# A change to a kernel

A Trainium2 kernel in raw Bass. Each change is traced through the code before it is run; then its result is given, and at the end why.

## The inputs

From the reference program:

~~~python
D_MODEL = 1024
BATCH = 1
SEQ = 512
DEPTH = 1
D_MIX = D_MODEL
D_HGRN = D_MIX // 2
HGRN_HEAD_DIM = 128
HGRN_HEADS = D_HGRN // HGRN_HEAD_DIM
HGRN_CHUNK = 64
D_ATTN = D_MIX - D_HGRN
ATTN_HEAD_DIM = 64
ATTN_HEADS = D_ATTN // ATTN_HEAD_DIM
DILATED_PATTERNS = ((128, 1), (512, 4), (2048, 16))
D_IN_PROJ = 4 * D_HGRN + 3 * D_ATTN
N_EXPERTS = 32
TOP_K = 4
D_EXPERT = D_MODEL
SWIGLU_ALPHA = 1.702
SWIGLU_LIMIT = 7.0
MOE_BLOCK = 128
NORM_EPS = 1e-6
kernel_name = 'hymba_hgrn2_dilated_moe_block'
_drawn_inputs = setup_inputs
def setup_inputs(seed: int = 0) -> dict:
    key = jax.random.key(seed)
    ks = jax.random.split(key, 16)
    f32 = jnp.float32
    nrm = lambda k, shape, scale: jax.random.normal(k, shape, f32) * scale
    return {
        'x': jax.random.normal(ks[0], (BATCH, SEQ, D_MODEL), f32),
        'norm1_g': 1.0 + nrm(ks[1], (DEPTH, D_MODEL), 0.02),
        'w_in': nrm(ks[2], (DEPTH, D_MODEL, D_IN_PROJ), D_MODEL ** -0.5),
        'hgrn_lb_logits': nrm(ks[3], (DEPTH + 1, D_HGRN), 0.5),
        'hgrn_norm_g': 1.0 + nrm(ks[4], (DEPTH, D_HGRN), 0.02),
        'attn_norm_g': 1.0 + nrm(ks[5], (DEPTH, D_ATTN), 0.02),
        'w_out': nrm(ks[6], (DEPTH, D_MIX, D_MODEL), D_MIX ** -0.5),
        'norm2_g': 1.0 + nrm(ks[7], (DEPTH, D_MODEL), 0.02),
        'router_w': nrm(ks[8], (DEPTH, D_MODEL, N_EXPERTS), D_MODEL ** -0.5),
        'router_b': nrm(ks[9], (DEPTH, N_EXPERTS), 0.01),
        'w_up': nrm(ks[10], (DEPTH, N_EXPERTS, D_MODEL, 2 * D_EXPERT), D_MODEL ** -0.5),
        'b_up': nrm(ks[11], (DEPTH, N_EXPERTS, 2 * D_EXPERT), 0.01),
        'w_down': nrm(ks[12], (DEPTH, N_EXPERTS, D_EXPERT, D_MODEL), D_EXPERT ** -0.5),
        'b_down': nrm(ks[13], (DEPTH, N_EXPERTS, D_MODEL), 0.01),
        'final_norm_g': 1.0 + nrm(ks[14], (D_MODEL,), 0.02),
    }
def setup_inputs(seed=0):
    import zlib
    import numpy as np
    out = dict(_drawn_inputs(seed))
    spreads = {}
    factors = {'hgrn_norm_g': 3.163, 'b_up': 8.0, 'b_down': 8.0, 'final_norm_g': 2.872}
    for name, (base, spread) in spreads.items():
        noise = np.random.default_rng([zlib.crc32(name.encode()), seed]).standard_normal(out[name].shape)
        drawn = base * np.exp(spread * noise) if base else spread * noise
        out[name] = __import__('jax').numpy.asarray(drawn.astype(out[name].dtype))
    for name, factor in factors.items():
        out[name] = (out[name] * factor).astype(out[name].dtype)
    return out
~~~

## The kernel

This version passes the check below. Parts that the changes do not touch are left out, as marked.

~~~python
import math
from contextlib import ExitStack
import numpy as np
import concourse.bass as bass
from concourse import mybir
F32 = mybir.dt.float32
F32R = mybir.dt.float32r
BF16 = mybir.dt.bfloat16
I32 = mybir.dt.int32
ALU = mybir.AluOpType
ACT = mybir.ActivationFunctionType
AX = mybir.AxisListType
P = 128
SEQ = 512
TT = SEQ // P
D = 1024
DK = D // P
HALF = D // 2
# ... lines 19 to 22 left out
NCH = SEQ // CH
NE = 32
TOPK = 4
NF = 2 * D
EPS = 1e-6
# ... lines 28 to 31 left out
MAXX = 24
TURNS = ((0, 2), (2, 6), (6, MAXX))
NEG = -1e30
RAW = 18
UPC = DK
DNC = DK // 2
NC = UPC + DNC
LARGES = (NE - 4) // 2
STEP = P // 4
BIG, LESS = 3, 2
BLK = BIG * STEP
BIAS_ROWS = 3 * NE
QUARTER = D // 4
PEELED = 28
AFTER = PEELED
OVER_PAIR = 3
# ... lines 48 to 52 left out
def shape_constants():
    p = np.arange(P)[:, None]
    f = np.arange(P)[None, :]
    cols = {}
# ... lines 57 to 61 left out
    for delta in range(TT - 1, -1, -1):
        d = P * delta + p - f
        count = np.zeros((P, P))
# ... lines 65 to 80 left out
    at, where = 0, {}
# ... lines 82 to 85 left out
def hybrid_moe_block(nc, x, norm1_g, w_in, lb_logits, hgrn_g, attn_g, w_out, norm2_g, router_w,
# ... lines 87 to 89 left out
    w_up, b_up, w_down, b_down = w_up[0], b_up[0], w_down[0], b_down[0]
# ... lines 91 to 93 left out
    with ctx:
        sems = {}
        def S(name):
            if name not in sems:
                sems[name] = ctx.enter_context(nc.semaphore(name))
            return sems[name]
        top = [16512]
        def at(name, shape, dt=F32):
            size = int(np.prod(shape[1:])) * (2 if dt is BF16 else 4)
            t = nc.alloc_sbuf_tensor_at(name, shape, dt, offset=top[0])
            top[0] += -(-size // 32) * 32
            return t
# ... lines 106 to 117 left out
        slot_tok = at("slot_tokens", [P, BIG, NE + 2])
        gate_t = at("gate_t", [P, BIG, NE + 2])
        block_off = at("block_off", [P, MAXX])
        small = at("small", [P, 336])
        CNT = at("counts_i", [P, 2 * MAXX + 8], I32)
        rb_rows = at("rb_rows", [P, NE])
        shared = top[0]
        def over(name, shape, offset, dt=F32):
            return nc.alloc_sbuf_tensor_at(name, shape, dt, offset=offset)
        X = at("x_rows", [P, TT, D])
# ... lines 128 to 185 left out
        LG = over("router_work", [P, 8, TT * NE], oa0)
        assert v0 + 32768 <= oa0 and oa0 + 8192 <= hg0
        assert top[0] <= hg0 + 49152
        pair_at = [hg0, hg0 + 16384, hg0 + 32768, ht0, fk0 + 16384, v0, wb0 + 16384, fk0, wb0]
        pair_raw = [over(f"w_raw_pair{n}", [P, 2 * NF], pair_at[n]) for n in range(RAW // 2)]
        raw = [pair_raw[n // 2][:, n % 2 * NF:(n % 2 + 1) * NF] for n in range(RAW)]
        assert fk0 + 24576 == g0 and g0 + 8192 == v0
        xg0 = v0 + 16384
        XG = over("gathered", [P, D], xg0)
        XQ = over("gathered_quarters", [P, BIG, QUARTER], xg0)
        xq = over("x_slots_turned", [P, BIG, DK, STEP], xg0 + 4096)
        xs = over("x_slots", [P, DK, BLK], xg0 + 4096)
        LN = over("lin", [P, BIG * 256], xg0 + 7168)
        GL = over("glu", [P, BIG, 256], xg0 + 7168)
# ... lines 200 to 208 stand in the diff
        SEL = at("slot_sel", [P, TT, P])
        SEL1 = at("slot_sel_next", [P, TT, P])
        BSU = at("bias_sel_up", [BIAS_ROWS, STEP], BF16)
        ID = at("expert_ids", [P, NE + 2], I32)
        ES = at("bias_row_at", [P, NE + 1])
        cut_row = at("cut_row", [P, NE])
# ... lines 215 to 220 stand in the diff
        TW = over("turn_work", [P, TOPK, TT, NE], oa0 + 4096)
        TP = over("turn_pos_work", [P, TOPK, TT, NE], oa0 + 6144)
        TA = over("turn_sel", [P, TOPK, TT, BLK], oa0)
# ... lines 224 to 226 left out
        TB = over("turn_vals", [P, TOPK, TT, NE, 2], spent)
        tokens = over("token_numbers", [P, SEQ], spent)
        SELT = [over(f"token_sel{g}", [P, SEQ], (spent + 2048, sel0, sel0 + 2048)[g], F32R) for g in range(BIG)]
# ... lines 230 to 241 stand in the diff
        den, rden = small[:, 56:72], small[:, 72:88]
        ss2, r2 = small[:, 328:336].rearrange("p (t n) -> p t n", n=2), small[:, 92:96]
        mean2 = small[:, 88:92]
# ... lines 245 to 247 left out
        rtmp = small[:, 192:224]
# ... lines 249 to 251 left out
        warm = small[:, 280:284]
# ... lines 253 to 268 left out
        def scored_in(h):
            pair, tiles = ((h + 2) // 2, (2, 3)) if h % 2 == 0 else ((h + 3) // 2, (0, 1))
# ... lines 271 to 289 left out
        for i in range(TT):
            before = [("h2T", i - 1, n) for n in range(2) if i]
# ... lines 292 to 303 left out
        def bank(*name):
# ... lines 305 to 325 left out
        Tflat = PS[:, 6:8, :].rearrange("p b f -> p (b f)")
        Uflat = PS[:, 0:BIG, :].rearrange("p b (m f t two) -> p (b m) t f two", m=2, t=4, two=2)
        Yflat = PS[:, 3:5, :].rearrange("p b f -> p (b f)")
# ... lines 329 to 335 stand in the diff
        xs_ready = S("xs_ready")
        sel_ready, idxg_ready = S("sel_ready"), S("idxg_ready")
        slot_ready = S("slot_ready")
# ... lines 339 to 341 left out
        a_ready, a_turned = S("a_ready"), S("a_turned")
        y_high, y_low, token_sel, moved, added = S("y_high"), S("y_low"), S("token_sel"), S("moved"), S("added")
        order_ready, ids_ready = S("order_ready"), S("ids_ready")
        class Chunks:
            def __init__(self, reg, mul, off):
                self.reg, self.mul, self.off = reg, mul, off
            def count(self, n, extra=0):
                return self.reg * self.mul + (self.off + n + extra)
            def slot(self, n):
                return (self.off + n) % RAW
            def landed(self, n):
                return self.reg * (self.mul // RAW * 16) + ((self.off + n) // RAW + 1) * 16
            def reused(self, n):
                return self.off + n >= RAW
            def left(self, n):
                return self.count(n, 2 - RAW)
        class FurtherChunks(Chunks):
            def slot(self, n):
                return 2 * OVER_PAIR + n
            def landed(self, n):
                return self.reg * 16 + (self.off // RAW + 1) * 16
            def left(self, n):
                return self.count(n, 2 - NC)
        CHUNKS = [("up", c) for c in range(UPC)] + [("down", c) for c in range(DNC)]
        def step_chunks(p):
            return Chunks(0, 0, UPC + NC * (p - 1))
        def over_chunks(j):
            return FurtherChunks(j, NC, NC * NE)
        FIRST, SECOND, END = Chunks(0, 0, 0), step_chunks(1), step_chunks(NE)
        assert OVER_PAIR * 2 >= NC * NE % RAW
        def groups(p):
            return BIG if p < 2 or (p % 2 == 1 and p < NE - 1) else LESS
        class Place:
# ... lines 375 to 387 stand in the diff
            return row[:, k:k + (P - 1) * DK + 1:DK]
        def quarter(j):
            return slice(j * STEP, (j + 1) * STEP)
        block = ctx.enter_context(nc.Block())
        @block.sync
        def _(sp):
            xv = x.rearrange("(t p) d -> p t d", p=P)
            for i in range(TT):
                sp.dma_start(X[:, i, :], xv[:, i, :]).then_inc(S(f"x_in{i}"), 16)
# ... lines 397 to 402 left out
            for c in range(4 * len(GORDER)):
                if c == 2:
                    sp.dma_start(C[:, 2 * P:], consts[:, 2 * P:CW]).then_inc(S("c_rest"), 16)
                    sp.dma_start(rb_rows[:, :], router_b.to_broadcast([P, NE])).then_inc(S("rb_in"), 16)
                    sp.wait_ge(S("zero_rows"), 1)
                    sp.dma_start(normed_dram[SEQ:SEQ + P, :], ZR[:, :]).then_inc(S("zeros_out"), 16)
                if c == 6:
                    for n in range(3):
                        sp.dma_start(bias_raw[n * NE:(n + 1) * NE, :], b_up).then_inc(S("bias_in"), 16)
                    for j in range(4):
                        sp.dma_start(bias_down[quarter(j), :], b_down[:, j * QUARTER:(j + 1) * QUARTER]).then_inc(S("bias_down_in"), 16)
# ... lines 414 to 427 left out
            def load_pair(q, n, m, e):
                kind, c = CHUNKS[n]
                if q.reused(m):
                    sp.wait_ge(chunk_used, q.left(m))
                if kind == "up":
                    src = w_up[bass.ds(e, 1), c * P:(c + 2) * P, :].rearrange("e (p t) n -> p (e t n)", t=2)
                else:
                    src = w_down[bass.ds(e, 1), 2 * c * P:2 * (c + 2) * P, :].rearrange("e (p t) n -> p (e t n)", t=4)
                sp.dma_start(pair_raw[q.slot(m) // 2][:, :], src).then_inc(raw_landed[q.slot(m) // 2], 16)
# ... lines 437 to 445 left out
            sp.dma_start(G2[:, :], norm2_g.to_broadcast([P, D])).then_inc(S("g2_in"), 16)
# ... lines 447 to 461 left out
            load_pair(SECOND, 10, 10, 0)
            def expert_at(n):
                return sp.value_load(ID[0:1, bass.ds(n, 1)], min_val=0, max_val=NE - 1)
# ... lines 465 to 490 stand in the diff
            pool.memset(warm[:, 0:1], 1.0).then_inc(S("warm"), 1)
            pool.memset(ZR[:, :], 0.0).then_inc(S("zero_rows"), 1)
            for h in range(HH):
                pool.wait_ge(S("g_high"), h + 1)
                pool.tensor_tensor(GLo[:, h, :], G[:, h, :], GH[:, h, :].bitcast(F32), ALU.subtract).then_inc(S("g_low"), 1)
            for m in range(4):
                n, k = m // 2, m % 2 * 2
                pool.wait_ge(S("w_hgrn_high"), m + 1)
                pool.tensor_tensor(WOL[:, 0, n, k:k + 2, :], Wb[:, 0, n, k:k + 2, :], WGH[:, n, k:k + 2, :].bitcast(F32),
                                   ALU.subtract).then_inc(S("w_hgrn_low"), 1)
            for m in range(4):
                n, k = m // 2, m % 2 * 2
                pool.wait_ge(S("w_out_high"), m + 1)
                pool.tensor_tensor(WOL[:, 1, n, k:k + 2, :], Wb[:, 1, n, k:k + 2, :], WOH[:, n, k:k + 2, :].bitcast(F32),
                                   ALU.subtract).then_inc(S("w_out_low"), 1)
            def gather(g, col):
                pool.sem_inc(S("rows_wanted"), 1)
                pool.tensor_copy(IDXG[0:BLK, 0:1], row_t[0:BLK, bass.ds(col, 1)]).then_inc(idxg_ready, 1)
                pool.wait_ge(idxg_ready, g + 1)
                pool.sem_inc(S("gathers_begun"), 1)
                pool.indirect_dma_start(XG[:, :], None, normed_dram, bass.IndirectOffsetOnAxis(IDXG[:, 0:1], 0),
                                        bounds_check=None, oob_is_err=False).then_inc(gathered, 16)
            def gather_quarters(p):
# ... lines 514 to 518 left out
                pool.sem_inc(S("rows_wanted"), 1)
# ... lines 520 to 522 left out
                pool.sem_inc(S("gathers_begun"), 1)
                for g in range(groups(p)):
                    pool.indirect_dma_start(XQ[:, g, :], None, normed_dram.rearrange("r (j f) -> (r j) f", j=4),
                                            bass.IndirectOffsetOnAxis(IDXQ[:, g:g + 1], 0),
                                            bounds_check=4 * SEQ - 1, oob_is_err=False).then_inc(gathered, 16)
            def expert_at(n):
                return pool.value_load(ID[0:1, bass.ds(n, 1)], min_val=0, max_val=NE - 1)
# ... lines 530 to 533 left out
            pool.sem_inc(idxg_ready, 2)
            pool.indirect_dma_start(XG[:, :], None, normed_dram, bass.IndirectOffsetOnAxis(IDXG[:, 0:1], 0),
                                    bounds_check=None, oob_is_err=False).then_inc(gathered, 16)
            pool.wait_ge(S("quarter_rows"), 1)
            pool.wait_ge(ids_ready, 1)
            for p in range(2, NE):
# ... lines 540 to 545 stand in the diff
                        pool.wait_ge(slot_ready, j + 1)
                        pool.wait_ge(gathered, (j + rows_before(NE - 1)) * 16)
                        gather(j + 2, 0)
        def root(act, r, mean):
            act.activation(r, mean, ACT.Sqrt).then_inc(S("root"), 1)
        def hgrn_exps(act, h):
# ... lines 552 to 558 left out
            act.activation(KE[:, b, :], DD[:, :], ACT.Exp, scale=-1.0).then_inc(S("exps"), 1)
# ... lines 560 to 563 left out
        def _(act):
            act.wait_ge(S("warm"), 1)
            act.activation(warm[:, 1:2], warm[:, 0:1], ACT.Sqrt).then_inc(S("tables"), 1)
            for i in range(TT):
                act.wait_ge(S(f"x_in{i}"), 16)
                if i:
                    act.wait_ge(S("ss1"), i)
# ... lines 571 to 695 left out
            def expert_at(n):
                return act.value_load(ID[0:1, bass.ds(n, 1)], min_val=0, max_val=NE - 1)
            def y_highs(n, column, banks):
                for g in range(n):
                    ins = act.activation(YP[0][g][:, :], banks[:, g, :], ACT.Copy, scale=gate_t[:, g, bass.ds(column, 1)])
                    if g:
                        ins.then_inc(y_high, 1)
            def outputs(q, down_chunks_end):
                act.wait_ge(chunk_used, down_chunks_end)
                if q.nth:
                    act.wait_ge(moved, q.nth * 2)
                y_highs(q.n, expert_at(q.expert), Yp2)
# ... lines 708 to 727 left out
            for i in range(TT):
                for n in range(2):
                    freed(act, "x2", i, n)
                    c = slice(n * 512, (n + 1) * 512)
                    act.activation(H2[:, i, c], X[:, i, c], ACT.Square, accum_out=ss2[:, i, n:n + 1]).then_inc(S("ss2"), 1)
                    if i and n == 0:
                        router_half(i - 1, 1)
                act.wait_ge(S("mean_eps"), 5 + i)
                root(act, r2[:, i:i + 1], mean2[:, i:i + 1])
            router_half(TT - 1, 1)
            act.activation(warm[:, 3:4], warm[:, 0:1], ACT.Exp).then_inc(S("tables"), 1)
            act.wait_ge(S("lg_shifted"), 1)
            act.activation(LG[:, 1, :], LG[:, 1, :], ACT.Exp).then_inc(S("lg_exp"), 1)
            act.activation(warm[:, 2:3], warm[:, 0:1], ACT.Silu).then_inc(S("tables"), 1)
            act.wait_ge(chunk_used, 1)
# ... lines 743 to 747 left out
            act.activation(GT[:, :], gates_T, ACT.Copy).then_inc(S("gates_turned"), 1)
            act.wait_ge(ids_ready, 1)
            moe_step(1, SECOND, None, groups(1))
            act.wait_ge(S("turn_gates"), 1)
            for p in range(2, PEELED):
# ... lines 753 to 766 stand in the diff
                        act.wait_ge(S("items_ready"), 1)
                        ex = act.value_load(CNT[0:1, bass.ds(j + MAXX, 1)], min_val=0, max_val=NE - 1)
                        bias_row(BSU, of_expert(ex), bsu_ready)
                        silu(j + NE, BIG, over_chunks(j).count(UPC))
# ... lines 771 to 783 stand in the diff
            def link(ins):
                link_count[0] += 1
                ins.then_inc(S("dve_link"), 1)
                dve.wait_ge(S("dve_link"), link_count[0])
            def mean_eps(dst, src, n):
                dve.tensor_scalar(dst, src, 1.0 / n, EPS, ALU.mult, ALU.add).then_inc(S("mean_eps"), 1)
            roots = [0]
            def refined(r, mean, tmp):
                roots[0] += 1
                dve.wait_ge(S("root"), roots[0])
                link(dve.reciprocal(r, r))
                link(dve.tensor_tensor(tmp, r, r, ALU.mult))
                link(dve.scalar_tensor_tensor(tmp, tmp, -0.5, mean, ALU.mult, ALU.mult))
                return dve.scalar_tensor_tensor(r, tmp, 1.5, r, ALU.add, ALU.mult)
            def spread(col, n):
                return col.unsqueeze(2).broadcast_to([P, col.shape[1], n])
            def row_scales(r):
                mean_eps(ss1[:, r], ss1[:, r], D)
                refined(r1[:, r], ss1[:, r], rtmp[:, r]).then_inc(S("r1"), 1)
            def scaled_rows(i):
                dve.tensor_scalar(XN[:, i, :], X[:, i, :], r1[:, i:i + 1], None, ALU.mult).then_inc(S("xn"), 1)
            dve.wait_ge(S("ss1"), 2)
            row_scales(slice(0, 2))
            dve.wait_ge(S("r1"), 1)
# ... lines 808 to 911 left out
            for h in range(HH):
# ... lines 913 to 925 left out
                for c in range(1, NCH):
# ... lines 927 to 932 left out
                    if c >= NCH - 4:
                        last = {NCH - 4: 3, NCH - 3: 0, NCH - 2: 1, NCH - 1: 2}[c]
# ... lines 935 to 1058 left out
            def slots_of(tiles):
                cols = slice(tiles[0] * NE, (tiles[-1] + 1) * NE)
# ... lines 1061 to 1121 left out
            last = small[:, 128:160]
            def further_blocks():
# ... lines 1124 to 1135 left out
            def block_starts():
# ... lines 1137 to 1143 left out
            def block_offsets():
# ... lines 1145 to 1152 left out
            def block_values():
# ... lines 1154 to 1188 left out
            def turn_values():
                sel, pos = LG[:, 2, :], LG[:, 7, :]
# ... lines 1191 to 1194 left out
                turn = cst("iota")[:, 1:1 + TOPK].unsqueeze(2).broadcast_to([P, TOPK, TT * NE])
# ... lines 1196 to 1207 left out
            def turn_rows():
                dve.wait_ge(S("turn_rows"), 1)
                rows = Yflat[0:BLK, 512:512 + 2 * NE].rearrange("p (e two) -> p e two", two=2)
# ... lines 1211 to 1231 left out
            def a_rows(q, n, slots):
                dve.wait_ge(a_ready, q + 1)
                dve.transpose(slots[:, 0:n, :, :].rearrange("p g b s -> p (g b s)"), GL[:, 0:n, :].rearrange("p g f -> p (g f)")
                              ).then_inc(a_turned, 1)
            def swiglu(q, n):
# ... lines 1237 to 1241 left out
                dve.scalar_tensor_tensor(GL[:, 0:n, :].rearrange("p g f -> p (g f)"), sig, SILU_LIMIT, lin, ALU.min, ALU.mult
                                         ).then_inc(a_ready, 1)
            def y_lows(highs, n, column, banks):
                for g in range(n):
                    if g != 1:
                        dve.wait_ge(y_high, highs + max(g, 1))
                    ins = dve.scalar_tensor_tensor(YP[1][g][:, :], banks[:, g, :], gate_t[:, g, bass.ds(column, 1)],
                                                   YP[0][g][:, :].bitcast(F32), ALU.mult, ALU.subtract)
                ins.then_inc(y_low, 1)
            def token_sels(n, column, sels):
                for g in range(n):
                    ins = dve.tensor_scalar(sels[g][:, :], tokens[:, :], slot_tok[:, g, bass.ds(column, 1)], None, ALU.is_equal)
                ins.then_inc(token_sel, 1)
# ... lines 1255 to 1260 stand in the diff
                        dve.wait_ge(moved, k * 2 + (i // 2 + 1))
                    add_tile(i, MOVE_BANK)
            def expert_at(n):
                return dve.value_load(ID[0:1, bass.ds(n, 1)], min_val=0, max_val=NE - 1)
            def outputs(q):
                y_lows(q.highs, q.n, expert_at(q.expert), Yp2)
                add_moved(q.nth, range(TT))
# ... lines 1268 to 1274 stand in the diff
                if n_next is None:
                    a_rows(p, n, As_last)
                    return
                for blocks in also:
                    blocks()
                dve.wait_ge(chunk_used, q.count(NC))
                a_rows(p, n, As)
            slot_values()
            for i in range(TT):
                dve.tensor_scalar(SEL1[:, i, :], slot_rank[:, :], pos_t[:, i, 1:2], None, ALU.is_equal).then_inc(sel_ready, 1)
# ... lines 1285 to 1295 left out
            dve.wait_ge(chunk_used, FIRST.count(UPC))
            x_rows(X1, groups(1))
            turn_rows()
            for i in range(TT):
                dve.wait_ge(S(f"normed_out{i}"), 16)
# ... lines 1301 to 1307 stand in the diff
                moe_step(p, step_chunks(p), Place(p - 2), Place(p - 1), groups(p), groups(p + 1) if p < NE - 1 else None)
            dve.wait_ge(S("blocks_known"), 1)
# ... lines 1310 to 1323 stand in the diff
                    r = slice(2 * n, 2 * n + 2)
                    dve.wait_ge(S("ssf"), 2 * n + 2)
                    mean_eps(ss1[:, r], ss1[:, r], D)
                    link(refined(r1[:, r], ss1[:, r], rtmp[:, 0:2]))
                    for i in range(2 * n, 2 * n + 2):
                        dve.scalar_tensor_tensor(YF[:, i, :], X[:, i, :], r1[:, i:i + 1], GF[:, :], ALU.mult, ALU.mult
# ... lines 1330 to 1336 stand in the diff
                        ex = dve.value_load(CNT[0:1, bass.ds(j + MAXX, 1)], min_val=0, max_val=NE - 1)
                        make_sel(ex, block_off[:, bass.ds(j, 1)])
                        slot_rows(j * 2 + OVER, 0)
# ... lines 1340 to 1345 left out
                        dve.wait_ge(added, j * TT + (ADDS + TT))
# ... lines 1347 to 1350 left out
        def _(pe):
# ... lines 1352 to 1379 left out
            def project(g, j):
                c = 4 * GORDER.index(g) + j
                rows = g in ("v", "av")
# ... lines 1383 to 1441 left out
            def hgrn_outputs(h):
# ... lines 1443 to 1446 left out
                for i in range(TT):
                    pe.matmul(o[:, i, :], A[:, b, i, :], V[:, i, h * P:(h + 1) * P], start=(i == 0), stop=False,
                              skip_group_check=True)
                for c in range(1, NCH):
                    r = slice(c % 4 * CH, (c % 4 + 1) * CH)
                    ins = pe.matmul(o[r, c // 4, :], QB[:, b, c * CH:(c + 1) * CH], ST[:, c, :], start=False, stop=(c == NCH - 1),
                                    skip_group_check=True)
# ... lines 1454 to 1463 left out
            def hgrn_share(n):
                i, half = n // 2, n % 2
# ... lines 1466 to 1542 left out
            def places(t):
                o = begin("pos") if t == 0 else bank("pos")
                counts_of = o[:, 0:(TT + 1) * NE].rearrange("p (t e) -> p t e", e=NE)
                sel = LG[:, 2, t * NE:(t + 1) * NE]
# ... lines 1547 to 1610 left out
            def x_transposed(g, use, n):
# ... lines 1612 to 1614 left out
                rows = n * STEP
# ... lines 1616 to 1629 left out
            def up_chunk(q, c, n, turned=False):
                if c % 2 == 0:
                    pe.wait_ge(raw_landed[q.slot(c) // 2], q.landed(c))
                w = raw[q.slot(c)]
                for g in range(n):
                    slots = xq[:, g, c, :] if turned else xs[:, c, quarter(g)]
                    for j in range(4):
                        ins = pe.matmul(U[quarter(j), g, :], slots, up_columns(w, j), start=False, stop=(c == UPC - 1))
                ins.then_inc(chunk_used, 1)
            def down_biases(turn):
                for i in (2 * turn, 2 * turn + 1):
# ... lines 1641 to 1666 stand in the diff
                    pe.wait_ge(token_sel, k + 1)
                    pe.wait_ge(y_low, k + 1)
                    if not isinstance(k, int) or k:
                        pe.wait_ge(added, adds)
                else:
                    pe.wait_ge(added, adds + 2)
                biased = isinstance(k, int) and k == 0
                if biased:
# ... lines 1675 to 1681 stand in the diff
                    pe.wait_ge(t_free, X1 + 1)
                else:
                    pe.wait_ge(xs_ready, p - 1)
# ... lines 1685 to 1690 left out
                else:
                    pe.wait_ge(y_low, moved.nth + 1)
                    if n_before == BIG:
# ... lines 1694 to 1700 stand in the diff
            pe.wait_ge(t_free, X0 + 1)
            for c in range(UPC):
                up_chunk(FIRST, c, groups(0), True)
# ... lines 1704 to 1710 left out
            moe_step(1, SECOND, None, groups(0), groups(1), groups(2))
            for p in range(2, PEELED):
                moe_step(p, step_chunks(p), Place(p - 2), groups(p - 1), groups(p), groups(p + 1))
# ... lines 1714 to 1730 stand in the diff
                with pe.If(nx > turn):
                    with pe.Fori(first, end) as j:
                        pe.wait_ge(S("items_ready"), 1)
                        ex = pe.value_load(CNT[0:1, bass.ds(j + MAXX, 1)], min_val=0, max_val=NE - 1)
                        q = over_chunks(j)
                        pe.wait_ge(added, j * TT + ADDS)
# ... lines 1737 to 1762 left out
~~~

## The check

Each version is built for the chip and then run in the instruction-level simulator with its race detector on. The run must end, and the outputs must be finite and agree with the reference within bounds. A version can fail by a data race, a semaphore race, a deadlock, NaN or inf, wrong values, a read of memory that it has not written, or a refusal by the build. The simulator fills memory that was never written with NaN and refuses most reads of bytes that still belong to an earlier tile.

## Change 1, to the kernel above

~~~diff
--- before.py
+++ after.py
@@ -200,9 +200,10 @@
         SG = over("sig", [P, BIG * 256], xg0 + 10240)
         As = over("a_slots", [P, BIG, 2 * DNC, STEP], xg0 + 13312)
         As_last = over("a_slots_last", [P, LESS, 2 * DNC, STEP], xg0 + 4096)
-        SELT_last = [over(f"token_sel_last{g}", [P, SEQ], xg0 + 2048 * g, F32R) for g in range(LESS)]
+        SELT_last = over("token_sel_last", [P, SEQ], xg0, F32R)
         y_piece_at = [[oa0, oa0 + 1024, oa0 + 4096], [oa0 + 2048, oa0 + 3072, oa0 + 5120]]
         YP = [[over(f"y_part{part}_group{g}", [P, 256], y_piece_at[part][g], F32R) for g in range(BIG)] for part in range(2)]
+        YP_last = [[YP[part][2], over(f"y_last_part{part}", [P, 256], xg0 + 2048 + part * 1024, F32R)] for part in range(2)]
         assert oa0 + 9216 <= hg0
         top[0] = hg0 + 49152
         sel0 = top[0]
@@ -215,6 +216,8 @@
         itf2 = at("item_small", [P, MAXX])
         IDXG = at("gather_rows", [P, 1], I32)
         row_q = at("row_quarters", [P, BIG, NE], I32)
+        slot_pair = at("slot_tokens_pair", [P, NE])
+        gate_pair = at("gates_pair", [P, NE])
         IDXQ = at("gather_quarters", [P, BIG], I32)
         assert top[0] <= nc.sbuf_usable_end, (top[0], nc.sbuf_usable_end)
         order_work = over("order_work", [P, 8 * NE], oa0 + 4096)
@@ -230,12 +233,13 @@
         items = over("item_work", [P, MAXX, NE], oa0 + 6144)
         GT = over("gates_T", [P, SEQ], oa0 + 6144)
         itw = over("block_work", [P, 2 * TT, NE], xg0 + 3072)
-        GF = over("final_g_rows", [P, D], pair_at[OVER_PAIR + 2])
+        GF = over("final_g_rows", [P, D], xg0 + 9216)
         YF = over("final_out", [P, TT, D], pair_at[OVER_PAIR + 1])
         PS = ctx.enter_context(nc.psum_tensor("psum", [P, 8, 512], F32))
         vec_T = small[:, 0:24]
         g1c, lbc, hgc, agc = small[:, 0:8], small[:, 8:16], small[:, 16:20], small[:, 20:24]
         ss1, r1 = small[:, 24:28], small[:, 28:32]
+        ss_half, mean_half = small[:, 0:4], small[:, 4:8]
         lbe = small[:, 32:40]
         lbm, lbz, lb, oml = small[:, 40:44], small[:, 44:48], small[:, 48:52], small[:, 52:56]
         mx, nmx = small[:, 224:240], small[:, 240:256]
@@ -329,7 +333,8 @@
         Yp2 = Yflat.rearrange("p (g f) -> p g f", f=256)
         Xp = Tflat.rearrange("p (g f) -> p g f", f=QUARTER)
         gates_T = PS[:, 5, :]
-        Yp_last = PS[:, 0, :].rearrange("p (g f) -> p g f", f=256)
+        Yp_last = [PS[:, 2, 0:256], PS[:, 3, 0:256]]
+        HALF_BANKS = [((4, 5), (6, 7)), ((0, 1), (2, 4))]
         raw_landed = [S(f"raw_landed{s}") for s in range(RAW // 2)]
         chunk_used = S("chunk_used")
         t_full, t_free = S("t_full"), S("t_free")
@@ -375,13 +380,13 @@
             def __init__(self, p):
                 self.n, self.nth, self.expert = groups(p), p, p
                 self.highs = sum(groups(q) - 1 for q in range(p))
-        HIGHS = sum(groups(p) - 1 for p in range(NE))
-        ADDS = NE * TT - 2
+        HIGHS = sum(groups(p) - 1 for p in range(NE - 2))
+        ADDS = NE * TT
         X0, ROWS, X1 = range(3)
         def use_x(e):
             return e + 1
         OVER = use_x(1) + 1
-        MOVE_BANK, LAST_BANK = 4, 0
+        MOVE_BANK = 4
         def rows_before(p):
             return 1 + sum(groups(q) for q in range(2, p + 1))
         def d_of_chunk(row, k):
@@ -465,26 +470,52 @@
             sp.wait_ge(ids_ready, 1)
             for p in range(2, PEELED):
                 step(step_chunks(p), expert_at(p), expert_at(p - 1))
-            for p in range(AFTER, NE):
+            for p in range(AFTER, NE - 1):
                 step(step_chunks(p), expert_at(p), expert_at(p - 1))
-            e31 = expert_at(NE - 1)
-            for n in range(UPC, NC, 2):
-                load_pair(END, n, n - UPC, e31)
+            def landing(q, m, pair, half):
+                return S(f"half_landed{pair}") if half == 0 else raw_landed[q.slot(m) // 2]
+            q, e_up, e_down = step_chunks(NE - 1), expert_at(NE - 1), expert_at(NE - 2)
+            for n in range(0, UPC, 2):
+                load_pair(q, n, n, e_up)
+            for pair in range(2):
+                m = UPC + 2 * pair
+                sp.wait_ge(chunk_used, q.left(m))
+                rows = w_down[bass.ds(e_down, 1), pair * HALF:(pair + 1) * HALF, :].rearrange("e (p t) n -> p (e t) n", t=4)
+                for half in range(2):
+                    sp.dma_start(raw[q.slot(m) + half].rearrange("p (t n) -> p t n", t=2), rows[:, 2 * half:2 * half + 2, :]
+                                 ).then_inc(landing(q, m, pair, half), 16)
+            for pair in range(2):
+                m = 2 * pair
+                sp.wait_ge(chunk_used, END.left(m))
+                cols = slice(pair * HALF, (pair + 1) * HALF)
+                for half in range(2):
+                    rows = w_down[bass.ds(e_up, 1), half * HALF:(half + 1) * HALF, cols].rearrange("e (p t) n -> p (e t) n", t=4)
+                    sp.dma_start(raw[END.slot(m) + half].rearrange("p (t n) -> p t n", t=4), rows
+                                 ).then_inc(landing(END, m, 2 + pair, half), 16)
             sp.wait_ge(S("blocks_known"), 1)
             nx = sp.value_load(CNT[0:1, 0:1], min_val=0, max_val=len(TURNS))
+            outv = out.rearrange("(t p) d -> p t d", p=P)
+            final_gains = final_g.rearrange("(o d) -> o d", o=1).to_broadcast([P, D])
+            with sp.If(nx < 1):
+                sp.wait_ge(a_ready, NE)
+                sp.dma_start(GF[:, :], final_gains).then_inc(S("gf_in"), 16)
+                for i in range(TT):
+                    sp.wait_ge(S("out_first"), i + 1)
+                    sp.wait_ge(S("out_second"), i + 1)
+                    sp.dma_start(outv[:, i, :], YF[:, i, :]).then_inc(S("stored"), 16)
             for turn, (first, end) in enumerate(TURNS):
                 with sp.If(nx > turn):
                     sp.wait_ge(S("items_ready"), 1)
                     with sp.Fori(first, end) as j:
                         ex = sp.value_load(CNT[0:1, bass.ds(j + MAXX, 1)], min_val=0, max_val=NE - 1)
                         step(over_chunks(j), ex, ex)
-            more = sp.value_load(CNT[0:1, 1:2], min_val=0, max_val=MAXX)
-            sp.wait_ge(chunk_used, more * NC + (NC * NE - UPC + 2))
-            sp.dma_start(GF[:, :], final_g.rearrange("(o d) -> o d", o=1).to_broadcast([P, D])).then_inc(S("gf_in"), 16)
-            outv = out.rearrange("(t p) d -> p t d", p=P)
-            for i in range(TT):
-                sp.wait_ge(S("out_ready"), i + 1)
-                sp.dma_start(outv[:, i, :], YF[:, i, :]).then_inc(S("stored"), 16)
+            with sp.If(nx > 0):
+                more = sp.value_load(CNT[0:1, 1:2], min_val=0, max_val=MAXX)
+                sp.wait_ge(chunk_used, more * NC + NC * NE)
+                sp.dma_start(GF[:, :], final_gains).then_inc(S("gf_in"), 16)
+                for i in range(TT):
+                    sp.wait_ge(S("out_ready"), i + 1)
+                    sp.dma_start(outv[:, i, :], YF[:, i, :]).then_inc(S("stored"), 16)
             sp.wait_ge(S("stored"), 16 * TT)
         @block.gpsimd
         def _(pool):
@@ -540,6 +571,11 @@
                 gather_quarters(p)
             pool.wait_ge(S("blocks_known"), 1)
             nx = pool.value_load(CNT[0:1, 0:1], min_val=0, max_val=len(TURNS))
+            with pool.If(nx < 1):
+                pool.wait_ge(S("gf_in"), 16)
+                for i in range(TT):
+                    pool.wait_ge(added, ADDS - 2 * TT + i + 1)
+                    pool.tensor_tensor(YF[:, i, 0:HALF], X[:, i, 0:HALF], GF[:, 0:HALF], ALU.mult).then_inc(S("first_scaled"), 1)
             for turn, (first, end) in enumerate(TURNS):
                 with pool.If(nx > turn):
                     with pool.Fori(first, end) as j:
@@ -753,14 +789,36 @@
                 moe_step(p, step_chunks(p), Place(p - 2), groups(p))
             for p in range(AFTER, NE):
                 moe_step(p, step_chunks(p), Place(p - 2), groups(p))
-            outputs(Place(NE - 2), END.count(0))
-            last_column = expert_at(NE - 1)
-            act.wait_ge(moved, NE * 2 - 2)
-            act.wait_ge(chunk_used, END.count(DNC))
-            y_highs(LESS, last_column, Yp_last)
             act.wait_ge(S("blocks_known"), 1)
             nx = act.value_load(CNT[0:1, 0:1], min_val=0, max_val=len(TURNS))
             more = act.value_load(CNT[0:1, 1:2], min_val=0, max_val=MAXX)
+            before, last_column = expert_at(NE - 2), expert_at(NE - 1)
+            act.wait_ge(chunk_used, END.count(0))
+            act.wait_ge(moved, (NE - 2) * 2)
+            for n in range(2):
+                act.activation(YP[0][n][:, :], Yp2[:, n, :], ACT.Copy, scale=gate_pair[:, bass.ds(before, 1)]).then_inc(S("late_high"), 1)
+            with act.If(nx < 1):
+                act.activation(warm[:, 1:2], warm[:, 0:1], ACT.Sqrt).then_inc(S("tables"), 1)
+            for n in range(2):
+                act.wait_ge(chunk_used, END.count(2 * n + 2))
+                act.activation(YP_last[0][n][:, :], Yp_last[n], ACT.Copy, scale=gate_pair[:, bass.ds(last_column, 1)]
+                               ).then_inc(S("late_high"), 1)
+            with act.If(nx < 1):
+                for n, sums in enumerate((ss_half, ss1)):
+                    for i in range(TT):
+                        act.wait_ge(added, ADDS - (2 - n) * TT + i + 1)
+                        act.activation(YF[:, i, HALF:], X[:, i, n * HALF:(n + 1) * HALF], ACT.Square, accum_out=sums[:, i:i + 1]
+                                       ).then_inc(S("ssf"), 1)
+                        if n and i == 1:
+                            act.wait_ge(S("mean_eps"), 5 + TT)
+                            root(act, r1[:, 0:2], ss1[:, 0:2])
+                for i in range(TT):
+                    if i == 1:
+                        act.wait_ge(S("mean_eps"), 6 + TT)
+                        root(act, r1[:, 2:4], ss1[:, 2:4])
+                    act.wait_ge(S("first_scaled"), i + 1)
+                    act.wait_ge(S("final_root"), i // 2 + 1)
+                    act.activation(YF[:, i, 0:HALF], YF[:, i, 0:HALF], ACT.Copy, scale=r1[:, i:i + 1]).then_inc(S("out_first"), 1)
             for turn, (first, end) in enumerate(TURNS):
                 with act.If(nx > turn):
                     with act.Fori(first, end) as j:
@@ -771,13 +829,13 @@
                         act.wait_ge(chunk_used, over_chunks(j).count(NC))
                         act.wait_ge(moved, (j + NE) * 2)
                         y_highs(BIG, 0, Yp2)
-            act.activation(warm[:, 1:2], warm[:, 0:1], ACT.Sqrt).then_inc(S("tables"), 1)
-            for i in range(TT):
-                act.wait_ge(added, more * TT + (ADDS - TT + i + 1))
-                act.activation(YF[:, i, :], X[:, i, :], ACT.Square, accum_out=ss1[:, i:i + 1]).then_inc(S("ssf"), 1)
-                if i % 2:
-                    act.wait_ge(S("mean_eps"), 5 + TT + i // 2)
-                    root(act, r1[:, i - 1:i + 1], ss1[:, i - 1:i + 1])
+            with act.If(nx > 0):
+                for i in range(TT):
+                    act.wait_ge(added, more * TT + (ADDS - TT + i + 1))
+                    act.activation(YF[:, i, :], X[:, i, :], ACT.Square, accum_out=ss1[:, i:i + 1]).then_inc(S("ssf"), 1)
+                    if i % 2:
+                        act.wait_ge(S("mean_eps"), 5 + TT + i // 2)
+                        root(act, r1[:, i - 1:i + 1], ss1[:, i - 1:i + 1])
         @block.vector
         def _(dve):
             link_count = [0]
@@ -1255,6 +1313,23 @@
             def add_tile(i, first_bank):
                 x_tile, half = X[:, i, :].rearrange("p (j f) -> p j f", j=4), slice(i % 2 * 256, i % 2 * 256 + 256)
                 dve.tensor_tensor(x_tile, x_tile, PS[:, first_bank:first_bank + 4, half], ALU.add).then_inc(added, 1)
+            def add_half(n, i):
+                banks = HALF_BANKS[n][i // 2]
+                x_half = X[:, i, n * HALF:(n + 1) * HALF].rearrange("p (j f) -> p j f", j=2)
+                moved_half = PS[:, banks[0]:banks[1] + 1:banks[1] - banks[0], i % 2 * 256:i % 2 * 256 + 256]
+                dve.tensor_tensor(x_half, x_half, moved_half, ALU.add).then_inc(added, 1)
+            def pair_columns():
+                for g in range(2):
+                    r = slice(2 * g * STEP, 2 * (g + 1) * STEP)
+                    dve.tensor_copy(slot_pair[r, :], slot_tok[r, g, 0:NE])
+                    ins = dve.tensor_copy(gate_pair[r, :], gate_t[r, g, 0:NE])
+                ins.then_inc(S("pair_columns"), 1)
+            def pair_sel(column, sel):
+                dve.tensor_scalar(sel[:, :], tokens[:, :], slot_pair[:, bass.ds(column, 1)], None, ALU.is_equal).then_inc(token_sel, 1)
+            def pair_low(late_highs, column, low, products, high):
+                dve.wait_ge(S("late_high"), late_highs)
+                return dve.scalar_tensor_tensor(low[:, :], products, gate_pair[:, bass.ds(column, 1)], high[:, :].bitcast(F32),
+                                                ALU.mult, ALU.subtract)
             def add_moved(k, tiles):
                 for i in tiles:
                     if i % 2 == 0:
@@ -1268,7 +1343,10 @@
             def moe_step(p, q, moved, before, n, n_next, also=()):
                 if moved is not None:
                     outputs(moved)
-                token_sels(before.n, expert_at(before.expert), SELT)
+                if p == NE - 1:
+                    pair_sel(expert_at(before.expert), SELT[0])
+                else:
+                    token_sels(before.n, expert_at(before.expert), SELT)
                 if n_next is not None:
                     x_turned(p + 1, q.count(UPC))
                 swiglu(p, n)
@@ -1301,7 +1379,7 @@
             swiglu(0, groups(0))
             a_rows(0, groups(0), As)
             moe_step(1, SECOND, None, Place(0), groups(1), groups(2))
-            blocks_in = {2: (further_blocks, block_starts), 3: (block_offsets, block_values)}
+            blocks_in = {2: (further_blocks, block_starts), 3: (block_offsets, block_values), 4: (pair_columns,)}
             for p in range(2, PEELED):
                 moe_step(p, step_chunks(p), Place(p - 2), Place(p - 1), groups(p), groups(p + 1), blocks_in.get(p, ()))
             for p in range(AFTER, NE):
@@ -1310,14 +1388,44 @@
             dve.wait_ge(S("items_ready"), 1)
             nx = dve.value_load(CNT[0:1, 0:1], min_val=0, max_val=len(TURNS))
             last_column = expert_at(NE - 1)
-            y_lows(Place(NE - 2).highs, LESS, expert_at(NE - 2), Yp2)
-            token_sels(LESS, last_column, SELT_last)
-            add_moved(NE - 2, range(2))
+            before_column = expert_at(NE - 2)
+            for n in range(2):
+                ins = pair_low(2, before_column, YP[1][n], Yp2[:, n, :], YP[0][n])
+            ins.then_inc(y_low, 1)
+            pair_sel(last_column, SELT_last)
+            pair_low(3, last_column, YP_last[1][0], Yp_last[0], YP_last[0][0]).then_inc(S("first_low"), 1)
             dve.wait_ge(moved, NE * 2 - 2)
-            y_lows(Place(NE - 1).highs, LESS, last_column, Yp_last)
+            add_half(0, 0)
+            add_half(0, 1)
+            pair_low(4, last_column, YP_last[1][1], Yp_last[1], YP_last[0][1]).then_inc(y_low, 1)
+            add_half(0, 2)
+            add_half(0, 3)
+            dve.wait_ge(moved, NE * 2)
             for i in range(TT):
-                dve.wait_ge(moved, NE * 2 - 1 + i // 2)
-                add_tile(i, LAST_BANK if i < 2 else MOVE_BANK)
+                add_half(1, i)
+            def finish_halves():
+                dve.wait_ge(S("ssf"), TT)
+                link(dve.tensor_scalar(mean_half, ss_half, 1.0 / D, EPS, ALU.mult, ALU.add))
+                def mean(n):
+                    r = slice(2 * n, 2 * n + 2)
+                    dve.wait_ge(S("ssf"), TT + 2 * n + 2)
+                    dve.scalar_tensor_tensor(ss1[:, r], ss1[:, r], 1.0 / D, mean_half[:, r], ALU.mult, ALU.add).then_inc(S("mean_eps"), 1)
+                def scale(i):
+                    dve.scalar_tensor_tensor(YF[:, i, HALF:], X[:, i, HALF:], r1[:, i:i + 1], GF[:, HALF:], ALU.mult, ALU.mult
+                                             ).then_inc(S("out_second"), 1)
+                def final_root(n):
+                    r = slice(2 * n, 2 * n + 2)
+                    refined(r1[:, r], ss1[:, r], rtmp[:, 0:2]).then_inc(S("final_root"), 1)
+                    dve.wait_ge(S("final_root"), n + 1)
+                dve.wait_ge(S("gf_in"), 16)
+                mean(0)
+                final_root(0)
+                scale(0)
+                mean(1)
+                scale(1)
+                final_root(1)
+                scale(2)
+                scale(3)
             def finish():
                 dve.wait_ge(S("gf_in"), 16)
                 for n in range(TT // 2):
@@ -1330,7 +1438,8 @@
                                                  ).then_inc(S("out_ready"), 1)
             links, rooted = link_count[0], roots[0]
             with dve.If(nx < 1):
-                finish()
+                finish_halves()
+            link_count[0], roots[0] = links, rooted
             for turn, (first, end) in enumerate(TURNS):
                 with dve.If(nx > turn):
                     with dve.Fori(first, end) as j:
@@ -1641,26 +1750,64 @@
                     for j in range(4):
                         pe.matmul(PS[:, MOVE_BANK + j, i % 2 * 256:i % 2 * 256 + 256], GT[quarter(j), i * P:(i + 1) * P],
                                   bias_down[quarter(j), :], start=(i % 2 == 0), stop=False, skip_group_check=True)
-            def down_chunk(q, m, c, n, slots=As, banks=Yp2):
+            def down_chunk(q, m, c, n):
                 if c % 2 == 0:
                     pe.wait_ge(raw_landed[q.slot(m) // 2], q.landed(m))
                 for h in range(2):
                     for g in range(n):
                         for j in range(4):
                             at_w = h * D + j * 256
-                            ins = pe.matmul(banks[quarter(j), g, :], slots[:, g, 2 * c + h, :], raw[q.slot(m)][:, at_w:at_w + 256],
+                            ins = pe.matmul(Yp2[quarter(j), g, :], As[:, g, 2 * c + h, :], raw[q.slot(m)][:, at_w:at_w + 256],
                                             start=(c + h == 0 and g % 2 == 0), stop=(c == DNC - 1 and h == 1),
                                             skip_group_check=True)
                 ins.then_inc(chunk_used, 1)
-            def move_turn(turn, n, sels, bank, first=True, last=True):
+            def half_landed(q, m, pair, half):
+                if half == 0:
+                    pe.wait_ge(S(f"half_landed{pair}"), 16)
+                else:
+                    pe.wait_ge(raw_landed[q.slot(m) // 2], q.landed(m))
+            def pair_chunk(q, m, c):
+                half_landed(q, m, c // 2, c % 2)
+                for h in range(2):
+                    for n in range(2):
+                        for g in range(LESS):
+                            for j in range(2):
+                                at_w = h * D + n * HALF + j * 256
+                                ins = pe.matmul(Yp2[quarter(2 * g + j), n, :], As[:, g, 2 * c + h, :], raw[q.slot(m)][:, at_w:at_w + 256],
+                                                start=(c + h + n == 0), stop=(c == DNC - 1 and h == 1), skip_group_check=True)
+                ins.then_inc(chunk_used, 1)
+            def last_chunk(n, half):
+                m = 2 * n + half
+                half_landed(END, m, 2 + n, half)
+                for t in range(4):
+                    for g in range(LESS):
+                        for j in range(2):
+                            at_w = t * HALF + j * 256
+                            ins = pe.matmul(Yp_last[n][quarter(2 * g + j), :], As_last[:, g, 4 * half + t, :],
+                                            raw[END.slot(m)][:, at_w:at_w + 256], start=(half + t == 0), stop=(half == 1 and t == 3))
+                ins.then_inc(chunk_used, 1)
+            def move_half(n, sel, parts, first):
+                pe.sem_inc(S("moves_begun"), 1)
+                for phase in range(2):
+                    for i in range(2):
+                        for part in range(2):
+                            for q in ((0, 1, 2, 3), (2, 3, 0, 1))[phase]:
+                                pair = (q // 2 + phase) % 2
+                                tile = 2 * pair + i
+                                ins = pe.matmul(PS[:, HALF_BANKS[n][pair][q % 2], i * 256:(i + 1) * 256],
+                                                sel[quarter(q), tile * P:(tile + 1) * P], parts[part][quarter(q), :],
+                                                start=(first and phase + i + part == 0),
+                                                stop=(not first and phase == 1 and part == 1), skip_group_check=True)
+                ins.then_inc(moved, 1)
+            def move_turn(turn, n, first):
                 pe.sem_inc(S("moves_begun"), 1)
                 for i in (2 * turn, 2 * turn + 1):
                     for g in range(n):
                         for part in range(2):
                             for j in range(4):
-                                ins = pe.matmul(PS[:, bank + j, i % 2 * 256:i % 2 * 256 + 256], sels[g][quarter(j), i * P:(i + 1) * P],
+                                ins = pe.matmul(PS[:, MOVE_BANK + j, i % 2 * 256:i % 2 * 256 + 256], SELT[g][quarter(j), i * P:(i + 1) * P],
                                                 YP[part][g][quarter(j), :], start=(first and i % 2 + g + part == 0),
-                                                stop=(last and g == n - 1 and part == 1), skip_group_check=True)
+                                                stop=(g == n - 1 and part == 1), skip_group_check=True)
                 ins.then_inc(moved, 1)
             def move(k, turn, n, adds):
                 if turn == 0:
@@ -1675,7 +1822,7 @@
                     pe.wait_ge(S("bias_down_in"), 64)
                     pe.wait_ge(S("gates_turned"), 1)
                     down_biases(turn)
-                move_turn(turn, n, SELT, MOVE_BANK, first=not biased)
+                move_turn(turn, n, not biased)
             def moe_step(p, q, moved, n_before, n, n_next):
                 up_bias(p, n)
                 if p == 1:
@@ -1694,7 +1841,10 @@
                         pe.wait_ge(added, moved.nth * TT + TT)
                 pe.wait_ge(a_turned, p)
                 for c in range(DNC):
-                    down_chunk(q, UPC + c, c, n_before)
+                    if p == NE - 1:
+                        pair_chunk(q, UPC + c, c)
+                    else:
+                        down_chunk(q, UPC + c, c, n_before)
             freed(pe, "pos")
             freed(pe, "x2", TT - 1, 1)
             up_bias(0, groups(0))
@@ -1714,17 +1864,21 @@
             for p in range(AFTER, NE):
                 moe_step(p, step_chunks(p), Place(p - 2), groups(p - 1), groups(p), groups(p + 1) if p < NE - 1 else None)
             pe.wait_ge(a_turned, NE)
-            for c in range(DNC):
-                if c == 1:
-                    move(NE - 2, 0, LESS, (NE - 2) * TT)
-                if c == 3:
-                    pe.wait_ge(added, ADDS - TT)
-                    move_turn(1, LESS, SELT, MOVE_BANK, last=False)
-                down_chunk(END, c, c, LESS, As_last, Yp_last)
+            last_chunk(0, 0)
+            pe.wait_ge(token_sel, NE - 1)
+            pe.wait_ge(y_low, NE - 1)
+            pe.wait_ge(added, ADDS - 2 * TT)
+            move_half(0, SELT[0], (YP[0][0], YP[1][0]), True)
+            last_chunk(0, 1)
+            last_chunk(1, 0)
             pe.wait_ge(token_sel, NE)
+            pe.wait_ge(S("first_low"), 1)
+            move_half(0, SELT_last, (YP_last[0][0], YP_last[1][0]), False)
+            last_chunk(1, 1)
+            pe.wait_ge(added, ADDS - 2 * TT + 2)
+            move_half(1, SELT[0], (YP[0][1], YP[1][1]), True)
             pe.wait_ge(y_low, NE)
-            move_turn(0, LESS, SELT_last, LAST_BANK)
-            move_turn(1, LESS, SELT_last, MOVE_BANK, first=False)
+            move_half(1, SELT_last, (YP_last[0][1], YP_last[1][1]), False)
             pe.wait_ge(S("blocks_known"), 1)
             nx = pe.value_load(CNT[0:1, 0:1], min_val=0, max_val=len(TURNS))
             for turn, (first, end) in enumerate(TURNS):
~~~

### Trace

1. Diff in order.
   - SBUF names: `SELT_last` becomes one [P, 512] tile at xg0. `YP_last` is new, at xg0+2048 and xg0+3072 and reusing `YP[part][2]`. `slot_pair` and `gate_pair` are new. `GF` moves to xg0+9216. `ss_half` and `mean_half` sit on small[:, 0:8].
   - PSUM: `Yp_last` is the first half of banks 2 and 3; `HALF_BANKS` names banks 4,5/6,7 and 0,1/2,4.
   - Counts: `HIGHS` stops at NE-2; `ADDS` is 128.
   - sync: the last weights load as half pairs on `half_landed0..3`; the final stores split by `nx`.
   - gpsimd: a `first_scaled` product.
   - scalar: `late_high`, half squares, `out_first`.
   - vector: pair helpers, half adds, `finish_halves`.
   - tensor: `pair_chunk`, `last_chunk`, `move_half`; `down_chunk` and `move_turn` lose arguments.

2. Weight slots. Step 31 has off = 8+12*30 = 368, so m=8 gives slot 16 and m=10 gives slot 378%18 = 0. END has off 380, slots 2..5. `left(m)` = off+m-16 frees both old chunks of a pair. Each pair gets one `raw_landed` add of 16 (half 1) plus its own `half_landed`. For slot 16, `landed` = (376//18+1)*16 = 336, which is 21 loads, indices 16..376. `FurtherChunks` at j=0 expects 352 on pairs 3..8, each loaded 21 times. Counts agree.

3. Weight layout. For the pair, t of 4 rows is split 0,1 and 2,3, each [P, 2, 1024] in 2048 words. `at_w = h*D + n*HALF + j*256` with index 2c+h is the old row order. For END, rows half*512.., columns of one half, t*512+n in the slot; index 4*half+t equals 2c+h. `at_w = t*HALF + j*256` matches. Both load the expert whose `As` is consumed: e_down = 30, e_up = 31.

4. `chunk_used`. 8 + 31*12 = 380 = `END.count(0)`. Four `last_chunk` calls reach 384 = NC*NE. ACT waits 382 and 384, after (0,1) and (1,1). Agrees with the overflow offset.

5. Does `last_chunk(1, ·)` destroy unread data? `Yp_last[1]` is bank 3, columns 0:256, which is `Yp2[:, 0, :]`. PE waits `y_low` NE-1 = 31 before `move_half(0, SELT[0], ...)`, and (1,0) is issued after it. `y_low` 31 rises on the second `pair_low`, after ACT's two copies (`late_high` 2) and the first `pair_low` on the FIFO VectorE. Closed. Bank 2 belonged to U group 2, last used by step 29 (steps 30 and 31 have two groups).

6. Start flags. `pair_chunk` starts at c=h=n=0 in each of four quadrants of bank 3; n=1 then finds cleared bits and overwrites, as the Trainium skill's PSUM page says of a zero region being bank × quadrants. `last_chunk` starts at half+t=0 per quadrant. In `move_half`, phase 0 i=0 part 0 visits q=0..3, thus all four banks once. Phase 1 swaps pairs: q2→pair 0 bank 0, q0→pair 1 bank 0. Each group reaches both token pairs, and column j = q%2 picks the bank, as `add_half` reads it. The slice 2:5:2 gives banks 2 and 4.

7. Could two row tiles hit one bank together? Within a phase each bank has one q. At the phase change q2 follows q0 in bank[0][0] four matmuls later, and must follow q2's own previous matmul, issued after q0's. The tensor page says matmuls start and end in program order; row tiles may still overlap in time. Here the row group reuse separates the writes, though only narrowly.

8. Move counts. Places 0..29 give `moved` 60; four halves give 61..64. ACT waits 60 before reusing YP, which covers `YP[0][2]` of the three-group place 29. DVE waited 60 in `add_moved(29)`. Half 0 adds wait 62, half 1 adds wait 64. `token_sel`: 30, then 31 and 32. `added`: 120, then 8 gives 128.

9. Does PE overwrite banks still being added? `move_half(0)` waits 120, so banks 4..7 are read. `move_half(1)` writes 0,1,2,4 after `added` 122, so banks 4,5 are read. Bank 2 was read under `first_low`; banks 0,1 were U, closed by `a_turned` 32. DVE may still read 6,7 or 3: disjoint banks.

10. Deadlock test. DVE: `first_low`, then `moved` 62, two adds, `late_high` 4, then adds, then `moved` 64. PE reaches 62 after `first_low`, issues `last_chunk(1,1)` before waiting for 122, so `late_high` 4 can come; `y_low` 32 follows. No cycle.

11. `pair_columns`: nobody waits on its semaphore. DVE runs it before step 4's `a_rows`; `a_turned` carries it to PE and `chunk_used` to ACT, so reads in step 31 are ordered. Quarters 2g, 2g+1 take group g from rows used across all partitions. The writers of `slot_tok` and `gate_t` are left out, but step 2 already uses them on DVE.

12. `GF` covers xg0+9216..13312: group 2 of LN/GL and all of SG. `a_ready` 32 comes after the last read of SG; the following transpose reads GL to 7168+2048 = 9216 only. `As` starts at 13312. `YF` is pair 4, last read by step 31's up chunks 0,1; its first writers wait `added` 121. With nx>0, GF waits for all chunks.

13. Final norm with nx<1. `ssf` runs to 8; `mean_half` waits 4, `mean(0)` 6, `mean(1)` 8. `mean_eps` 5+TT and 6+TT match, since `mean_half` uses `link` and no increment. ACT roots columns 0:2 after four of the half sums and two more, then squares tiles 2,3. Its i=0 output waits `final_root` 1, which needs only root 1; then `mean_eps` 6+TT needs `ssf` 8, already given. `scale(0)` follows the second square of tile 0. Pool writes the first half, ACT scales it in place after `first_scaled`; both are SBUF. The two squares writing one YF half follow each other in ScalarE's FIFO.

14. Restored counters: `link_count[0], roots[0] = links, rooted` follows the new branch, so the nx>0 path counts correctly. `y_high` for overflow starts at `HIGHS` without places 30,31, which now use `late_high`. SBUF growth is 256 bytes; the total cannot be formed.

15. Weighing. No step leads to a failure. The riskiest new access is `last_chunk(1, 0)` reusing bank 3; `pe.wait_ge(y_low, NE - 1)` closes it. Remaining doubt lies in the row-tile turn of step 7 and unseen overflow lines. A pass is forecast.

Verdict before the run: it passes the check (chance of passing: 78 in 100).

### Result

The version failed with a data race.

~~~text
PsumBankConflict: PSUM bank conflict (core 0): PE WRITE(psum) and the earlier PE WRITE(psum) both use PSUM bank 4, partitions 0-31, and nothing orders them: the earlier instruction is PE instruction #9313 and engine PE is only synchronized with PE instructions through #9284. PSUM collision: two Tensor Engine matmuls from different row tiles (stationary operands at SBUF partitions 0 and 64, tiling mode 32x128) write the same PSUM bank quadrant (partitions 0-127 and 0-127) without ordering. The PE array runs different row tiles of one tiling mode concurrently; on trn2 this is NRT error 1004 (PSUM_COLLISION) at 4 or more fp32 columns per matmul and silently wrong sums at 1-2 columns.
Prior Instruction I-18765 :  PE Matmult out=[dt.float32@psum_set+2304:[[4096, 128], [1, 256]]] in=[dt.float32r@y_part1_group0_137_set:[[256, 32], [1, 256]], dt.float32r@token_sel0_161_set+128:[[512, 32], [1, 128]]] start_tensor_calc=False stop_tensor_calc=False tile_size=(32, 128) tile_position=(0, 0) 
Current Instruction I-18769 :  PE Matmult out=[dt.float32@psum_set+2048:[[4096, 128], [1, 256]]] in=[dt.float32r@y_part0_group0_134_set+16384:[[256, 32], [1, 256]], dt.float32r@token_sel0_161_set+32768:[[512, 32], [1, 128]]] start_tensor_calc=False stop_tensor_calc=False tile_size=(32, 128) tile_position=(64, 0) 
~~~

## Why change 1 failed

Another version passed the same check. Against the failing version (the hunks that bear on the fault; 2 others are left out):

~~~diff
--- before.py
+++ after.py
@@ -1786,19 +1787,17 @@
                             ins = pe.matmul(Yp_last[n][quarter(2 * g + j), :], As_last[:, g, 4 * half + t, :],
                                             raw[END.slot(m)][:, at_w:at_w + 256], start=(half + t == 0), stop=(half == 1 and t == 3))
                 ins.then_inc(chunk_used, 1)
-            def move_half(n, sel, parts, first):
-                pe.sem_inc(S("moves_begun"), 1)
-                for phase in range(2):
-                    for i in range(2):
-                        for part in range(2):
-                            for q in ((0, 1, 2, 3), (2, 3, 0, 1))[phase]:
-                                pair = (q // 2 + phase) % 2
-                                tile = 2 * pair + i
-                                ins = pe.matmul(PS[:, HALF_BANKS[n][pair][q % 2], i * 256:(i + 1) * 256],
-                                                sel[quarter(q), tile * P:(tile + 1) * P], parts[part][quarter(q), :],
-                                                start=(first and phase + i + part == 0),
-                                                stop=(not first and phase == 1 and part == 1), skip_group_check=True)
-                ins.then_inc(moved, 1)
+            def move_half(n, phase, sel, parts, first):
+                for i in range(2):
+                    for part in range(2):
+                        for q in ((0, 1, 2, 3), (2, 3, 0, 1))[phase]:
+                            pair = (q // 2 + phase) % 2
+                            tile = 2 * pair + i
+                            ins = pe.matmul(PS[:, HALF_BANKS[n][pair][q % 2], i * 256:(i + 1) * 256],
+                                            sel[quarter(q), tile * P:(tile + 1) * P], parts[part][quarter(q), :],
+                                            start=(first and phase + i + part == 0),
+                                            stop=(not first and phase == 1 and part == 1), skip_group_check=True)
+                return ins
             def move_turn(turn, n, first):
                 pe.sem_inc(S("moves_begun"), 1)
                 for i in (2 * turn, 2 * turn + 1):
@@ -1868,17 +1867,28 @@
             pe.wait_ge(token_sel, NE - 1)
             pe.wait_ge(y_low, NE - 1)
             pe.wait_ge(added, ADDS - 2 * TT)
-            move_half(0, SELT[0], (YP[0][0], YP[1][0]), True)
+            pe.sem_inc(S("moves_begun"), 1)
+            move_half(0, 0, SELT[0], (YP[0][0], YP[1][0]), True).then_inc(S("crossed"), 1)
             last_chunk(0, 1)
+            pe.wait_ge(S("crossed"), 1)
+            move_half(0, 1, SELT[0], (YP[0][0], YP[1][0]), True).then_inc(moved, 1)
             last_chunk(1, 0)
             pe.wait_ge(token_sel, NE)
             pe.wait_ge(S("first_low"), 1)
-            move_half(0, SELT_last, (YP_last[0][0], YP_last[1][0]), False)
+            pe.wait_ge(moved, NE * 2 - 3)
+            move_half(0, 0, SELT_last, (YP_last[0][0], YP_last[1][0]), False).then_inc(S("crossed"), 1)
+            pe.wait_ge(S("crossed"), 2)
+            move_half(0, 1, SELT_last, (YP_last[0][0], YP_last[1][0]), False).then_inc(moved, 1)
             last_chunk(1, 1)
             pe.wait_ge(added, ADDS - 2 * TT + 2)
-            move_half(1, SELT[0], (YP[0][1], YP[1][1]), True)
+            move_half(1, 0, SELT[0], (YP[0][1], YP[1][1]), True).then_inc(S("crossed"), 1)
+            pe.wait_ge(S("crossed"), 3)
+            move_half(1, 1, SELT[0], (YP[0][1], YP[1][1]), True).then_inc(moved, 1)
             pe.wait_ge(y_low, NE)
-            move_half(1, SELT_last, (YP_last[0][1], YP_last[1][1]), False)
+            pe.wait_ge(moved, NE * 2 - 1)
+            move_half(1, 0, SELT_last, (YP_last[0][1], YP_last[1][1]), False).then_inc(S("crossed"), 1)
+            pe.wait_ge(S("crossed"), 4)
+            move_half(1, 1, SELT_last, (YP_last[0][1], YP_last[1][1]), False).then_inc(moved, 1)
             pe.wait_ge(S("blocks_known"), 1)
             nx = pe.value_load(CNT[0:1, 0:1], min_val=0, max_val=len(TURNS))
             for turn, (first, end) in enumerate(TURNS):
~~~

The message's pair lies inside the first `move_half(0, SELT[0], ...)`. Output +2304 is bank 4, columns 256 on: q=0, i=1, part 1, phase 0. Output +2048 is bank 4 again, with operands at partition 64: q=2, i=0, part 0, phase 1. `pair = (q // 2 + phase) % 2` with `HALF_BANKS[n][pair][q % 2]` sends row tile 0 and then row tile 64 to bank 4, four matmuls apart, with no wait between.

The rule is stated by the message and by the Trainium skill's PSUM page: different row tiles may not access one bank at the same time, and software must synchronise them.

In the passing kernel, `move_turn` pairs `quarter(j)` with bank `MOVE_BANK + j` (or `bank + j`), so in these moves each bank saw one row tile only.

The repair splits the phases. It increments `crossed` on the last matmul of phase 0 and waits on it before phase 1; waits on `moved` 61 and 63 separate successive calls on the same half. That is a real cure, since matmuls complete in order.

The hazard exists on a chip: the page measured error 1004 at 4 or more columns, and these write 256. Whether this exact pair overlaps in time was not run.

The trace in hindsight. Step 7 found the very pair, "q2 follows q0 in bank[0][0] four matmuls later", and then dismissed it: "Here the row group reuse separates the writes, though only narrowly". It assumed that q2's wait for its own earlier matmul orders it after q0's writes. That argues from timing, not from a wait, and the same step admitted that row tiles may overlap. The PSUM page it needed leaves that synchronisation to software, and no `wait_ge` stands between the phases in the printed loop.

Step 7 also never looked at call boundaries. Phase 0 of `move_half(1, SELT_last, ...)` returns row tile 0 to bank 0 after row tile 64, and `y_low` 32 hangs on `chunk_used` 384, from a `last_chunk` issued before that phase 1, so it does not wait for it. The passing version orders this with `moved` 63. On half 0 of the failing version `first_low` does cover the earlier call: it hangs on `chunk_used` 382, from `last_chunk(0, 1)`, which was issued after that call. The repair issues `last_chunk(0, 1)` before phase 1, so there it needs `moved` 61.

Step 13 closed the two squares writing one `YF` half by the queue's order alone. The message does not name them, and whether they would be reported was not run.

To carry over. When a change makes different 32-row tiles of the tensor engine, in one tiling mode, write one PSUM bank quadrant in turn, look for an explicit completion wait or an explicit drain between them; matmul order and reuse of a row group do not replace it.
